# A change to a kernel

A Trainium2 kernel in raw Bass. Each change is traced through the code before it is run; then its result is given, and at the end why.

## The inputs

From the reference program:

~~~python
D_MODEL = 1024
BATCH = 1
SEQ = 512
DEPTH = 2
DEC_BATCH = 1
DEC_SEQ = 64
PAST_LEN = 256
CHUNK = 64
Q_BLOCK = 128
H_A = 8
HD_A = 64
W_A = H_A * HD_A
H_B = 8
HD_B = 64
W_B = H_B * HD_B
H_IDX = 8
D_IDX = 64
MAX_SELECT = 256
N_BUCKETS = 32
MAX_DISTANCE = 128
LN_EPS = 1e-5
ALPHA = (2 * DEPTH) ** 0.25
BETA = (8 * DEPTH) ** -0.25
SB_SCALE = HD_A ** -0.5
ATT_SCALE = HD_B ** -0.5
SPLIT_SIZES = (W_A, W_A, W_A, W_A, W_B, HD_B, HD_B, W_B, H_IDX * D_IDX, D_IDX, H_IDX, D_MODEL, D_MODEL)
D_IN = 4 * W_A + 2 * W_B + 2 * HD_B + H_IDX * D_IDX + D_IDX + H_IDX + 2 * D_MODEL
kernel_name = 'stickbreak_dsa_hybrid_stream_step'
_drawn_inputs = setup_inputs
def setup_inputs(seed: int = 0) -> dict:
    key = jax.random.key(seed)
    ks = jax.random.split(key, 18)
    nrm = jax.random.normal
    f32 = jnp.float32
    col_scale = jnp.concatenate([jnp.full((n,), s, f32) for n, s in zip(
        SPLIT_SIZES, (1.0, 1.0, BETA, 1.0, 1.0, 1.0, BETA, 1.0, 1.0, 1.0, 1.0, 1.0, 1.0))])
    return {
        'x_prompt': nrm(ks[0], (BATCH, SEQ, D_MODEL), f32),
        'x_sample': nrm(ks[1], (DEC_BATCH, DEC_SEQ, D_MODEL), f32),
        'cache_sb_k': nrm(ks[2], (DEPTH, DEC_BATCH, PAST_LEN, H_A, HD_A), f32),
        'cache_sb_v': BETA * nrm(ks[3], (DEPTH, DEC_BATCH, PAST_LEN, H_A, HD_A), f32),
        'cache_dsa_k': nrm(ks[4], (DEPTH, DEC_BATCH, PAST_LEN, HD_B), f32),
        'cache_dsa_v': BETA * nrm(ks[5], (DEPTH, DEC_BATCH, PAST_LEN, HD_B), f32),
        'cache_idx_k': nrm(ks[6], (DEPTH, DEC_BATCH, PAST_LEN, D_IDX), f32),
        'ln_in_g': 1.0 + 0.02 * nrm(ks[7], (D_MODEL,), f32),
        'ln_in_b': 0.02 * nrm(ks[8], (D_MODEL,), f32),
        'w_in': nrm(ks[9], (DEPTH, D_MODEL, D_IN), f32) * (D_MODEL ** -0.5) * col_scale,
        'b_in': 0.02 * nrm(ks[10], (DEPTH, D_IN), f32),
        'w_proj_a': nrm(ks[11], (DEPTH, W_A, D_MODEL), f32) * (W_A ** -0.5),
        'w_proj_b': nrm(ks[12], (DEPTH, W_B, D_MODEL), f32) * (W_B ** -0.5),
        'w_out': nrm(ks[13], (DEPTH, D_MODEL, D_MODEL), f32) * (D_MODEL ** -0.5) * BETA,
        'ln_g': 1.0 + 0.02 * nrm(ks[14], (DEPTH, D_MODEL), f32),
        'ln_b': 0.02 * nrm(ks[15], (DEPTH, D_MODEL), f32),
        'rel_bias': 0.2 * nrm(ks[16], (N_BUCKETS, H_B), f32),
    }
def setup_inputs(seed=0):
    import zlib
    import numpy as np
    out = dict(_drawn_inputs(seed))
    spreads = {}
    factors = {'cache_sb_k': 8.0,
     'cache_sb_v': 8.0,
     'cache_dsa_k': 5.506,
     'cache_dsa_v': 4.447,
     'cache_idx_k': 4.958,
     'ln_in_g': 2.79,
     'ln_in_b': 2.923,
     'w_proj_b': 3.886,
     'rel_bias': 8.0}
    for name, (base, spread) in spreads.items():
        noise = np.random.default_rng([zlib.crc32(name.encode()), seed]).standard_normal(out[name].shape)
        drawn = base * np.exp(spread * noise) if base else spread * noise
        out[name] = __import__('jax').numpy.asarray(drawn.astype(out[name].dtype))
    for name, factor in factors.items():
        out[name] = (out[name] * factor).astype(out[name].dtype)
    return out
~~~

## The kernel

This version passes the check below. Parts that the changes do not touch are left out, as marked.

~~~python
import numpy as np
import concourse.bass as bass
from concourse import mybir
from contextlib import ExitStack
D = 1024
DEPTH = 2
SEQ = 512
DEC = 64
PAST = 256
TOK = DEC + SEQ
KEYS = PAST + TOK
NH = 8
# ... lines 13 to 22 left out
HALF = TOK // 2
# ... lines 24 to 45 left out
U = {x: n for n, x in enumerate(UNITS)}
# ... lines 47 to 58 left out
CHUNK_OF = [n for n, c in enumerate(CHUNKS) for _ in range(c[2])]
# ... lines 60 to 62 left out
T0 = U[("RA", 2 * J0)]
GROUP = []
for _k, _m in UNITS[:T0]:
# ... lines 66 to 79 left out
QAT = {x: n for n, x in enumerate(QUARTERS)}
N_PAIR = 2 * (4 - J0)
# ... lines 82 to 90 left out
BANK_AT = {x: n for n, x in enumerate(BANK_USES)}
# ... lines 92 to 94 left out
    kind, n, _ = CHUNKS[c]
# ... lines 96 to 103 left out
BIAS_COL = {"QA": 0, "KA": 4, "VA": 8, "GA": 12, "QB": 16, "KV": 20, "GB": 21, "QI": 25, "KI": 29, "RA": 30, "RB": 38}
NBIAS = 46
TILES = [(128 * i, 128) for i in range(4)] + [(SEQ, DEC)]
QI_AT = 128
FIRST_PAIR = 256
PROMPT_I = [3, 2, 1]
IDX = [("p", i) for i in PROMPT_I] + [("s", 0)]
N_IDX = len(IDX)
BT_ORDER = IDX + [("p", 0)]
# ... lines 113 to 118 left out
QA_HALF_AT = {p: n for p, (n, ks) in enumerate(QA_GROUPS) if ks[-1] == 7}
# ... lines 120 to 122 left out
    at = sum(128 * (j + 1) for j in range(i))
# ... lines 124 to 127 left out
TR_AFTER = {U[x] + (2 if x[0] == "KV" else 1): j for j, x in enumerate(TR)}
# ... lines 129 to 144 left out
def build(nc, A, outs):
# ... lines 146 to 150 left out
    scratch = nc.dram_tensor("rel_bias_rows", [128, NH, REL], f32, kind="Internal").ap()
    ctx = ExitStack()
    with ctx:
        def sb(name, shape, dt):
            return ctx.enter_context(nc.sbuf_tensor(name, shape, dt))
        def sem(name):
            return ctx.enter_context(nc.semaphore(name))
# ... lines 158 to 164 stand in the diff
        xT_lo = sb("xT_lo", [128, K8, TOK], f32r)
        raw = [sb(f"raw{s}", [128, 2048], f32) for s in range(2)]
        w_hi = [sb(f"w_hi{s}", [128, 1024], f32r) for s in range(2)]
        w_lo = [sb(f"w_lo{s}", [128, 1024], f32r) for s in range(2)]
        qy = sb("qy", [128, 8, TOK], f32)
        with nc.sbuf_tensor("w_sums", [128, 4, 4, 128], f32) as w_sums:
            pass
        with nc.sbuf_tensor("first_sums", [128, 2, 4, 128], f32), nc.sbuf_tensor("t24", [128, 4, HALF], f32) as t24:
# ... lines 173 to 176 left out
        before = sb("before", [128, 640], bf16)
# ... lines 178 to 181 left out
        with nc.sbuf_tensor("t1", [128, 4, HALF], f32) as t1:
            pass
        with nc.sbuf_tensor("t2_lo", [128, 4, HALF], f32r) as t2_lo:
# ... lines 185 to 187 left out
        with nc.sbuf_tensor("t3_lo", [128, 4, HALF], f32r) as t3_lo:
# ... lines 189 to 201 left out
        REGION = 19712
        with nc.sbuf_tensor("attn", [128, REGION], f32) as attn:
            pass
        with ExitStack() as layout:
            layout.enter_context(nc.sbuf_tensor("below_keys", [128, PAIRS * SEQ + PAIRS * 2 * DEC + PAIRS * KEYS + 7 * W], f32))
            kb_hi, kb_lo, ki_hi, ki_lo = (layout.enter_context(nc.sbuf_tensor(n, [128, KEYS], f32r))
                                          for n in ("kb_hi", "kb_lo", "ki_hi", "ki_lo"))
        with ExitStack() as layout:
            wo_hi = layout.enter_context(nc.sbuf_tensor("wo_hi", [128, 4, 1024], f32r))
            wo_lo = layout.enter_context(nc.sbuf_tensor("wo_lo", [128, 4, 1024], f32r))
        late_y_hi = sb("late_y_hi", [128, 8, TOK], f32r)
        late_y_lo = sb("late_y_lo", [128, 8, TOK], f32r)
        late_m = sb("late_m", [128, 8, 2 * TOK], f32r)
        late_m_hi = late_m[:, :, 0:TOK]
        late_m_both = late_m[:, :, SEQ:TOK + DEC]
        late_m_lo = late_m[:, :, TOK + DEC:2 * TOK]
        t2_hi = sb("t2_hi", [128, 4, HALF], f32r)
        sb("above_late", [128, REGION - 4 * 8 * TOK - 4 * HALF], f32)
# ... lines 220 to 240 left out
        tmp_T = view(o_x + 4 * KEYS + N_SC, 2, TOK)
# ... lines 242 to 244 left out
        gate = x_nat[:, :, :].rearrange("p a n -> p (a n)")[:, 0:8 * TOK].rearrange("p (m t) -> p m t", m=8)
# ... lines 246 to 250 left out
        r0 = o_x + 4 * KEYS + N_SC + 2 * TOK
# ... lines 252 to 261 left out
        gb = qy[:, 0:4, :].rearrange("p m t -> p (m t)")[:, 0:2 * D].rearrange("p (a n) -> p a n", a=2)
        ps = ctx.enter_context(nc.psum_tensor("ps", [128, 8, 512], f32))
# ... lines 264 to 283 left out
        s_lo = sem("lo_ready")
# ... lines 285 to 301 left out
        s_qhi = sem("query_hi_ready")
        s_kilo = sem("index_key_lo_ready")
        s_kblo = sem("softmax_key_lo_ready")
        s_qilo = sem("index_query_lo_ready")
        s_qblo = sem("softmax_query_lo_ready")
        s_kin = sem("ki_transposed")
        s_kinev = sem("ki_nat_ready")
        s_is = sem("index_scores_done")
# ... lines 310 to 315 left out
        s_lg = sem("logits_done")
# ... lines 317 to 437 left out
        def y_head(act, L, i):
# ... lines 439 to 441 left out
            nc.scalar.activation(late_y_hi[:, i, :], qy[:, y_row(i), :],
                                 mybir.ActivationFunctionType.Copy).then_inc(s_yhi, 1)
# ... lines 444 to 452 left out
        def _(sp):
# ... lines 454 to 456 left out
            def weights(c, L):
                if c < 2:
                    sp.wait_ge(s_lo, L * T0 + 1)
                    if L:
                        sp.wait_ge(s_wlo, L * 4)
                elif FIRST_UNIT[c - 2] < T0:
                    sp.wait_ge(s_lo, L * T0 + 1 + FIRST_UNIT[c - 1])
# ... lines 464 to 505 left out
            for p, t in enumerate(norm_order(DEPTH)):
                t0, n = TILES[t]
# ... lines 508 to 513 left out
        def _(pe):
            mm = nc.tensor.matmul
# ... lines 516 to 541 left out
            def x_transpose(L, t):
                t0, n = TILES[t]
# ... lines 544 to 555 left out
            for L in range(DEPTH):
# ... lines 557 to 563 left out
                def product(g, stationary, moving, rows_out, bank=None):
                    n = len(stationary)
                    for half in range(2):
                        out = ps[0:rows_out, (2 * (g % 2) if bank is None else bank) + half, 0:HALF]
                        for k in range(n):
                            (ah, al), (bh, bl) = stationary[k], moving[k]
                            for i, (a, b) in enumerate(((ah, bh), (ah, bl), (al, bh))):
                                last = mm(out, a, b[:, HALF * half:HALF * (half + 1)],
                                          start=(k == 0 and i == 0), stop=(k == n - 1 and i == 2))
                    last.then_inc(s_grp, 1)
                def dense(u):
                    kind, m = UNITS[u]
                    pe.wait_ge(s_lo, L * T0 + u + 2)
# ... lines 577 to 588 left out
                    if kind == "QI":
                        out = ps[:, 2 * (GROUP[u] % 2), 0:TOK - QI_AT]
                        for k in range(8):
                            for i, (a, b) in enumerate(((hi, xT_hi), (hi, xT_lo), (lo, xT_hi))):
                                last = mm(out, a[:, k, :], b[:, k, QI_AT:TOK], start=(k == 0 and i == 0),
# ... lines 594 to 598 left out
                def front(u, half):
                    if half == 0:
                        pe.wait_ge(s_lo, L * T0 + u + 2)
# ... lines 602 to 609 left out
                    cols = slice(cut, TOK) if half else slice(0, cut)
                    n = cols.stop - cols.start
                    for k in range(8):
                        for i, (a, b) in enumerate(((hi, xT_hi), (hi, xT_lo), (lo, xT_hi))):
                            last = mm(ps[0:rows_out, 2 * u + half, 0:n], a[:, k, :], b[:, k, cols],
# ... lines 615 to 633 left out
                for t in range(5):
                    t0, n = TILES[t]
                    last = nc.tensor.transpose(ps[0:n, 4, 72 * t:72 * t + 72], tmp_T[0:72, 0, t0:t0 + n],
# ... lines 637 to 651 left out
                pe.wait_ge(s_pastev, L * 3 + 3)
                pe.wait_ge(s_kilo, L * 4 + 4)
                pe.wait_ge(s_kinev, L + 1)
                def index_scores(s):
                    ti, h = divmod(s, NH)
                    tt, t0, n, k0, nk, _, _ = tile_of(*IDX[ti])
                    if ti == 0:
# ... lines 659 to 671 stand in the diff
                    wait_evacuated(g)
                    _, hi, lo = unit_views(u)
                    for half in range(2):
                        out = ps[:, 2 * (g % 2) + half, 0:HALF]
                        cols = slice(HALF * half, HALF * half + HALF)
                        for k in range(8):
                            if k % 4 == 0:
                                index_scores(s + 8 * half + k)
                                index_scores(s + 8 * half + k + 2)
                            for i, (a, b) in enumerate(((hi, xT_hi), (hi, xT_lo), (lo, xT_hi))):
                                last = mm(out, a[:, k, :], b[:, k, cols], start=(k == 0 and i == 0),
# ... lines 683 to 686 left out
                def to_token_major(j):
# ... lines 688 to 694 left out
                    for t in range(5):
                        t0, n = TILES[t]
                        if kind == "KA":
                            t0 = t0 + DEC if t < 4 else 0
                        b = 4 + 2 * (j % 2) + t // 4
                        last = nc.tensor.transpose(ps[0:n, b, 128 * (t % 4):128 * (t % 4) + 128],
                                                   src[:, t0:t0 + n], ident)
                    last.then_inc(s_tr, 1)
                for u in range(7, N_QA):
                    dense(u)
                    if L == 0 and u == 8:
                        rel_rows()
                    if L == 0 and u == 10:
                        pe.wait_ge(s_relc, 1)
                    if u in TR_AFTER:
# ... lines 710 to 728 stand in the diff
                def transpose_probs(s):
                    ti, h = divmod(s, NH)
                    _, _, n, _, nk, _, _ = tile_of(*BT_ORDER[ti])
                    pe.wait_ge(s_pn, L * N_B + s + 1)
                    if s >= 2:
                        pe.wait_ge(s_ptev, L * N_B + s - 1)
                    for b in range((nk + 127) // 128):
                        kn = min(128, nk - 128 * b)
# ... lines 737 to 739 left out
                def weigh_values(r):
                    kind, i = BT_ORDER[2 * r // PAIRS]
                    _, _, n, _, nk, _, _ = tile_of(kind, i)
# ... lines 743 to 745 left out
                    nb = (nk + 127) // 128
                    two = ps[:, 6, 0:256].rearrange("p (a n) -> p a n", a=2)
                    slots = prob_T[:, :, :].rearrange("p (a h) n -> p a h n", h=2)
                    for b in range(nb):
                        kn = min(128, nk - 128 * b)
                        tile = {0: 5, 1: 6, 2: 4}[b] if kind == "s" else b
                        for hh in range(2):
                            last = mm(two[64 * hh:64 * hh + 64, :, 0:n], kv_nat[0:kn, tile, HD:2 * HD],
                                      slots[0:kn, :, hh, n * b:n * b + n],
                                      start=(b == 0), stop=(b == nb - 1))
                    last.then_inc(s_pv, 1)
                def qa_group(n, ks):
                    u = N_QA + n // 2
                    if ks[0] == 0:
                        if n % 2 == 0:
                            pe.wait_ge(s_lo, L * T0 + u + 2)
# ... lines 762 to 768 left out
                    cols = slice(HALF * (n % 2), HALF * (n % 2) + HALF)
                    for k in ks:
                        for i, (a, b) in enumerate(((hi, xT_hi), (hi, xT_lo), (lo, xT_hi))):
                            last = mm(ps[:, 7, 0:HALF], a[:, k, :], b[:, k, cols],
# ... lines 773 to 775 left out
                def stick_z(p):
# ... lines 777 to 783 left out
                    if c == 2:
                        for n in range(2):
                            mm(ps[:, n, 256:256 + S_HALF], q_s[:, m, :, :],
                                      kT_a[:, m, S_HALF * n:S_HALF * n + S_HALF], start=True, stop=True)
                    for i, at, nk in A_TILES[c]:
                        for hh in range(2):
                            half = slice(64 * hh, 64 * hh + 64)
                            last = mm(ps[:, hh, at:at + nk], q_a[half, m, 128 * i:128 * i + 128],
                                      kT_a[half, m, PAST + DEC:PAST + DEC + nk], start=True, stop=True)
                    last.then_inc(s_z, 1)
                def stick_transpose(p):
# ... lines 795 to 801 left out
                    for hh in range(2):
                        for i, at, nk in A_TILES[c]:
                            for b in range(i + 1):
                                src = (256 if c == 2 else 512) * hh + at + 128 * b
                                bank, dst = (2, src) if c == 2 else (2 + hh, at + 128 * b)
                                last = nc.tensor.transpose(ps[:, bank, dst:dst + 128], a[:, src:src + 128], ident)
                    if c == 2:
                        for b, kn in enumerate(SS_KEYS):
# ... lines 810 to 812 left out
                def stick_values(p):
# ... lines 814 to 821 left out
                    for i, at, nk in A_TILES[c]:
                        for b in range(i + 1):
                            for hh in range(2):
                                w = wt[:, 0, 256 * hh + 128 * b:256 * hh + 128 * b + 128] if c == 2 else \
                                    wt[:, hh, at + 128 * b:at + 128 * b + 128]
                                last = mm(ps[64 * hh:64 * hh + 64, 6, 128 * i:128 * i + 128],
# ... lines 828 to 837 left out
                def dense_half(n):
                    u = N_G + n // 2
                    if n % 2 == 0:
                        pe.wait_ge(s_lo, L * T0 + u + 2)
# ... lines 842 to 938 left out
                def out_products(u, t, bank, first, last_k):
                    t0, nt = TILES[t]
                    _, hi, lo = unit_views(u)
                    q = (u - N_WO) % 4
                    if t == 4:
                        for k in range(2):
                            both = late_m_both[:, 2 * q + k, :]
                            for i, b in enumerate((hi, lo)):
                                last = mm(ps[:, bank, :], both, b[:, k, :],
                                          start=(first and k == 0 and i == 0), stop=(last_k and k == 1 and i == 1),
                                          skip_group_check=True)
# ... lines 950 to 952 left out
                    for k in range(2):
                        for i, (a, b) in enumerate(((late_m_hi, hi), (late_m_hi, lo), (late_m_lo, hi))):
                            last = mm(ps[0:nt, bank, :], a[:, 2 * q + k, t0:t0 + nt], b[:, k, :],
                                      start=(first and k == 0 and i == 0), stop=(last_k and k == 1 and i == 2),
                                      skip_group_check=True)
# ... lines 958 to 980 left out
        def _(act):
            act_f = nc.scalar.activation
            def head_of(L, u):
# ... lines 984 to 994 left out
                act_f(hi, src, ACT.Copy).then_inc(s_hi if u < T0 else s_whi, 1)
# ... lines 996 to 1005 left out
            def x_hi(i):
# ... lines 1007 to 1011 left out
                act_f(hi, src, ACT.Copy).then_inc(s_xhi, 1)
# ... lines 1013 to 1040 left out
            def norm_front(L):
                for t in range(6):
# ... lines 1043 to 1051 left out
                    if t >= 1:
                        t0, n = TILES[t - 1]
                        for kk in range(2):
                            i = 2 * t - 2 + kk
                            act.wait_ge(s_xt, L * 10 + i + 1)
                            act_f(xT_hi[:, 4 * kk:4 * kk + 4, t0:t0 + n],
                                  ps[:, 4 + i % 4, 0:4 * n].rearrange("p (k n) -> p k n", k=4),
                                  ACT.Copy).then_inc(s_xhi, 1)
# ... lines 1060 to 1065 left out
            act_f(gb_T[:, :], ps[:, 0, 0:16], ACT.Copy).then_inc(s_gbT, 1)
# ... lines 1067 to 1069 left out
            act_f(bias_all[:, :], ps[:, 3, 0:DEPTH * NBIAS], ACT.Copy).then_inc(s_biasall, 1)
            act.wait_ge(s_biasall, 1)
            for L in range(DEPTH):
                def head(u):
                    head_of(L, u)
                def evacuate(u):
# ... lines 1076 to 1082 left out
                    def put(dst, func=ACT.Identity, b=None, scale=1.0, s=src):
                        if L == 0 and u < 2:
                            act_f(dst[:, 0:FIRST_PAIR], ps[0:rows_in, bank, 0:FIRST_PAIR], func, bias=bias[0:rows_in, col:col + 1])
                            return act_f(dst[:, FIRST_PAIR:TOK], ps[0:rows_in, bank + 1, 0:TOK - FIRST_PAIR], func,
# ... lines 1087 to 1091 left out
                    elif kind == "QI" and m == 0:
                        last = put(qy[:, m, :])
                    elif kind == "QI":
                        last = act_f(qy[:, m, QI_AT:TOK], ps[:, bank, 0:TOK - QI_AT], ACT.Identity, bias=bias[:, col:col + 1])
                    elif kind == "QB":
                        last = put(qy[:, 4 + m, :], b=bias_q[:, 4 + m:5 + m], scale=-SCALE)
# ... lines 1098 to 1113 left out
                    else:
# ... lines 1115 to 1122 left out
                        last = put(qy[:, i, :], ACT.Sigmoid)
                    last.then_inc(s_ev, 1)
                def keys_hi(unit, dst, signal):
                    act.wait_ge(s_ev, L * N_EV + act_evacs(unit) + 1)
                    for half in range(2):
                        rows = slice(64 * half, 64 * half + 64)
                        act_f(dst[rows, PAST:PAST + DEC], tmp_T[0:64, 0 if unit == 0 else 1, SEQ:TOK], ACT.Copy)
                        last = act_f(dst[rows, PAST + DEC:KEYS], tmp_T[0:64, 0 if unit == 0 else 1, 0:SEQ], ACT.Copy)
                    last.then_inc(signal, 1)
                def queries_hi(u):
                    kind, m = UNITS[u]
                    act.wait_ge(s_ev, L * N_EV + act_evacs(u) + 1)
# ... lines 1135 to 1141 stand in the diff
                act_f(bias[:, :], bias_all[:, L * NBIAS:(L + 1) * NBIAS], ACT.Copy).then_inc(s_biasq, 1)
                act.wait_ge(s_biasq, L * 3 + 1)
                act_f(bias_q[:, 0:4], bias[:, 0:4], ACT.Copy, scale=SCALE).then_inc(s_biasq, 1)
                act_f(bias_q[:, 4:8], bias[:, 16:20], ACT.Copy, scale=-SCALE).then_inc(s_biasq, 1)
                act.wait_ge(s_biasq, L * 3 + 3)
                head(2)
                evacuate(0)
                keys_hi(0, ki_hi, s_kihi)
                evacuate(1)
                act.wait_ge(s_kin, L + 1)
                act_f(ki_nat[:, :, :], ps[:, 4, 0:360].rearrange("p (t c) -> p t c", t=5), ACT.Copy).then_inc(s_kinev, 1)
# ... lines 1153 to 1158 left out
                for bank, dst in ((4, ki_hi), (5, kb_hi)):
                    act_f(dst[:, 0:PAST], ps[:, bank, 0:PAST], ACT.Copy).then_inc(s_pastev, 1)
                act_f(kT_a[:, :, 0:PAST], ps[:, 6:8, :].rearrange("p a (b n) -> p (a b) n", b=2),
                      ACT.Copy).then_inc(s_pastev, 1)
# ... lines 1163 to 1166 left out
                for s in range(NH * N_IDX):
                    _, _, n, _, nk, _, _ = tile_of(*IDX[s // NH])
                    act.wait_ge(s_is, L * NH * N_IDX + s + 1)
                    if s >= RELUS:
                        act.wait_ge(s_acc, L * NH * N_IDX + s - RELUS + 1)
                    act_f(relu[0:n, s % RELUS, 0:nk], ps[0:n, 4 + s % 4, 0:nk], ACT.Relu).then_inc(s_relu, 1)
# ... lines 1173 to 1176 left out
                    if s == 23:
                        keys_hi(U[("KV", 0)], kb_hi, s_kbhi)
# ... lines 1179 to 1181 left out
                def token_major(j):
# ... lines 1183 to 1197 left out
                    act_f(dst, src, ACT.Copy).then_inc(s_trev, 1)
                for u in range(7, N_QA):
# ... lines 1200 to 1205 left out
                    if L == 0 and u == 8:
                        act.wait_ge(s_relp, 1)
                        act_f(rows[0:NH, :], ps[0:NH, 4, 0:REL], ACT.Copy).then_inc(s_relc, 1)
# ... lines 1209 to 1211 left out
                def exp_row(s):
                    ti, h = divmod(s, NH)
                    _, _, n, _, nk, _, _ = tile_of(*BT_ORDER[ti])
# ... lines 1215 to 1217 left out
                    c = slice(s % P_SLOTS, s % P_SLOTS + 1)
                    act_f(prob[0:n, s % P_SLOTS, 0:nk], prob[0:n, s % P_SLOTS, 0:nk], ACT.Exp, bias=row_min[0:n, c],
                          scale=-1.0, accum_out=row_sum[0:n, c]).then_inc(s_ex, 1)
                def move_probs(s):
                    ti, h = divmod(s, NH)
                    _, _, n, _, nk, _, _ = tile_of(*BT_ORDER[ti])
# ... lines 1224 to 1226 left out
                    full = nk // 128
                    last = act_f(prob_T[:, s % 4, 0:n * full], ps[:, 4 + s % 2, 0:n * full], ACT.Copy)
                    if nk % 128:
                        last = act_f(prob_T[0:nk % 128, s % 4, n * full:n * full + n],
                                     ps[0:nk % 128, 4 + s % 2, n * full:n * full + n], ACT.Copy)
# ... lines 1232 to 1257 left out
                def move_weights(p):
# ... lines 1259 to 1262 left out
                    if p % A_CHUNKS == 2:
                        act_f(wt[0:DEC, 1, 256:384], ps[0:DEC, 3, 256:384], ACT.Copy)
                        flat = wt.rearrange("p a n -> p (a n)")
                        act_f(flat[:, 0:768], ps[:, 2:4, :].rearrange("p a n -> p (a n)")[:, 0:768],
                              ACT.Copy).then_inc(s_wt, 1)
                    else:
                        act_f(wt, ps[:, 2:4, :], ACT.Copy).then_inc(s_wt, 1)
# ... lines 1270 to 1292 left out
                def quarter_head(Q):
# ... lines 1294 to 1300 left out
                    if Q < 4:
                        act.wait_ge(s_grp, L * NG + groups_through(T0 - 2 + Q // 2))
# ... lines 1303 to 1305 left out
                    act_f(hi, src, ACT.Copy).then_inc(s_qhi_w, 1)
                def token_sum_hi(dst, src, made):
                    act.wait_ge(s_tf, L * 14 + made)
                    act_f(dst, src, ACT.Copy).then_inc(s_th, 1)
                def merged_hi(m):
                    act.wait_ge(s_pr, L * 8 + m + 1)
                    act_f(late_m_hi[:, m, :], qy[:, sig_slot("RA", m), :], ACT.Copy).then_inc(s_mhi, 1)
                def pair_sigmoids(kind, J, next_quarters):
                    P = pair_of(kind, J)
# ... lines 1315 to 1376 left out
        def _(dve):
# ... lines 1378 to 1383 left out
            def layer_norm(L, p):
                done = L * 5
# ... lines 1386 to 1388 left out
                dve.wait_ge(s_mv, done + p + 1)
                row = x_nat[:, t, :]
                v.scalar_tensor_tensor(row, row, mean_var[:, t, 0:1], gb[:, 0, :], ALU.subtract,
                                       ALU.mult).then_inc(s_scaled, 1)
                dve.wait_ge(s_std, done + p + 1)
                v.reciprocal(rstd[:, t:t + 1], std[:, t:t + 1]).then_inc(s_rstd, 1)
                dve.wait_ge(s_rstd, done + p + 1)
                dve.wait_ge(s_scaled, done - 5 + p + 1)
                for half, signal in ((slice(0, 512), s_x0), (slice(512, D), s_x)):
                    v.scalar_tensor_tensor(x_nat[:, t, half], x_nat[:, t, half], rstd[:, t:t + 1], gb[:, 1, half],
                                           ALU.mult, ALU.add).then_inc(signal, 1)
            def x_rest(L, t):
                t0, n = TILES[t]
                for kk in range(2):
                    i = 2 * t + kk
                    dve.wait_ge(s_xhi, L * 10 + i + 1)
                    hi = xT_hi[:, 4 * kk:4 * kk + 4, t0:t0 + n].bitcast(f32)
                    v.tensor_tensor(xT_lo[:, 4 * kk:4 * kk + 4, t0:t0 + n],
                                    ps[:, 4 + i % 4, 0:4 * n].rearrange("p (k n) -> p k n", k=4), hi,
                                    ALU.subtract).then_inc(s_xlo, 1)
# ... lines 1409 to 1414 left out
            def first_norm(t):
# ... lines 1416 to 1418 left out
                for half, signal in ((slice(0, 512), s_x0), (slice(512, D), s_x)):
                    v.tensor_scalar(x_nat[:, t, half], x_nat[:, t, half], mean_var[:, t, 0:1], rstd[:, t:t + 1],
                                    ALU.subtract, ALU.mult).then_inc(signal, 1)
            def first_x_rest(i):
# ... lines 1423 to 1427 left out
                else:
                    lo = xT_lo[:, 4 * (i - 8):4 * (i - 8) + 4, SEQ:TOK]
                v.tensor_tensor(lo, src, hi.bitcast(f32), ALU.subtract).then_inc(s_xlo, 1)
# ... lines 1431 to 1440 left out
            def first_rest(u):
                dve.wait_ge(s_hi, u + 1)
                src, hi, lo = unit_views(u)
                v.tensor_tensor(lo, src, hi.bitcast(f32), ALU.subtract).then_inc(s_lo, 1)
# ... lines 1445 to 1468 left out
            for L in range(DEPTH):
                if L == 0:
# ... lines 1471 to 1473 left out
                    v.memset(before_s[:, 0:PAST], 0.0).then_inc(s_const_b, 1)
                    for n in range(2):
                        v.tensor_copy(before[:, 384 + 128 * n:512 + 128 * n], before_f).then_inc(s_const_b, 1)
                        r = slice(64 * n, 64 * n + 64)
                        v.tensor_copy(before_s[r, PAST:PAST + DEC], before_f[r, r]).then_inc(s_const_b, 1)
                    v.tensor_scalar(mask[:, 320:448], admit_f, -1.0, None, ALU.mult).then_inc(s_const_b, 1)
                    dve.wait_ge(s_const_b, 11)
# ... lines 1481 to 1488 stand in the diff
                        done = v.tensor_tensor(ki_lo[64 * half:64 * half + 64, slice(*key)], tmp_T[0:64, 0, slice(*tok)],
                                               ki_hi[0:64, slice(*key)].bitcast(f32), ALU.subtract)
                    done.then_inc(s_kilo, 1)
                query_lo(1)
                dve.wait_ge(s_pastT, L + 1)
                for n, (bank, hi, lo) in enumerate(((4, ki_hi, ki_lo), (5, kb_hi, kb_lo))):
                    dve.wait_ge(s_pastev, L * 3 + n + 1)
                    v.tensor_tensor(lo[:, 0:PAST], ps[:, bank, 0:PAST], hi[:, 0:PAST].bitcast(f32),
                                    ALU.subtract).then_inc(s_kilo, 1)
                for u in range(2, 5):
                    query_lo(u)
                for hh in range(2):
                    v.memset(q_s[64 * (1 - hh):64 * (1 - hh) + 64, :, hh, :], 0.0).then_inc(s_zero, 1)
# ... lines 1502 to 1504 left out
                def accumulate(ti):
                    kind, i = IDX[ti]
                    tt, _, n, _, nk, sc, _ = tile_of(kind, i)
                    acc = score[0:n, sc:sc + nk]
                    for h in range(NH):
# ... lines 1510 to 1512 left out
                        if h == 0:
                            v.tensor_scalar(acc, relu[0:n, s % RELUS, 0:nk], w, None, ALU.mult).then_inc(s_acc, 1)
                        else:
                            dve.wait_ge(s_acc, L * NH * N_IDX + s)
                            v.scalar_tensor_tensor(acc, relu[0:n, s % RELUS, 0:nk], w, acc, ALU.mult,
                                                   ALU.add).then_inc(s_acc, 1)
                for ti in range(N_IDX):
                    accumulate(ti)
                    if ti == 2:
                        dve.wait_ge(s_kbhi, L + 1)
                        for half in range(2):
                            for key, tok in (((PAST, PAST + DEC), (SEQ, TOK)), ((PAST + DEC, KEYS), (0, SEQ))):
                                done = v.tensor_tensor(kb_lo[64 * half:64 * half + 64, slice(*key)], tmp_T[0:64, 1, slice(*tok)],
                                                       kb_hi[0:64, slice(*key)].bitcast(f32), ALU.subtract)
                            done.then_inc(s_kblo, 1)
                dve.wait_ge(s_acc, L * NH * N_IDX + NH * N_IDX)
                for ti, (kind, i) in enumerate(IDX):
                    tt, _, n, _, nk, sc, mk = tile_of(kind, i)
                    acc = score[0:n, sc:sc + nk]
                    if kind == "p":
                        v.memset(score[0:CHUNK, sc + nk - CHUNK:sc + nk], BARRED).then_inc(s_top, 1)
# ... lines 1534 to 1542 left out
                    v.tensor_scalar(mask[0:n, mk:mk + nk], acc, TAKEN_BELOW, -NEG, ALU.is_gt,
                                    ALU.mult).then_inc(s_mask, 1)
                assert n_top == N_TOP
                def masked_logits(s):
                    ti, h = divmod(s, NH)
                    _, _, n, _, nk, _, _ = tile_of(*BT_ORDER[ti])
                    dve.wait_ge(s_lg, L * N_B + s + 1)
# ... lines 1550 to 1553 left out
                    v.tensor_tensor_reduce(out=prob[0:n, c, 0:nk], in0=ps[0:n, s % 4, 0:nk],
                                           in1=mask_bias[0:n, s % 2, 0:nk], scale=1.0, scalar=-TAKEN,
                                           op0=ALU.add, op1=ALU.min,
                                           accum_out=row_min[0:n, c:c + 1]).then_inc(s_rm, 1)
                def normalise(p):
                    ti, m = divmod(p, PAIRS)
                    _, _, n, _, nk, _, _ = tile_of(*BT_ORDER[ti])
# ... lines 1561 to 1566 left out
                    for hh in range(2):
                        x = prob[0:n, c + hh, 0:nk]
                        v.tensor_scalar(x, x, row_inv[0:n, c + hh:c + hh + 1], None, ALU.mult).then_inc(s_pn, 1)
                def yb_out(r):
                    ti, m = divmod(2 * r, PAIRS)
                    _, t0, n, _, _, _, _ = tile_of(*BT_ORDER[ti])
                    dve.wait_ge(s_pv, L * NBP // 2 + r + 1)
                    v.tensor_copy(qy[:, m:m + 2, t0:t0 + n],
                                  ps[:, 6, 0:256].rearrange("p (a n) -> p a n", a=2)[:, :, 0:n]).then_inc(s_yb, 1)
                def qa_half(n):
# ... lines 1577 to 1584 left out
                    else:
                        dve.wait_ge(s_grp, L * NG + groups_through(N_QA + m))
                        for hh in range(2):
# ... lines 1588 to 1641 left out
                def ya_out(m):
                    dve.wait_ge(s_av, L * NP + A_CHUNKS * m + A_CHUNKS)
                    v.tensor_copy(qy[:, 4 + m, SEQ:TOK], ps[:, 7, 0:DEC]).then_inc(s_ya, 1)
                    v.tensor_copy(qy[:, 4 + m, 0:SEQ], ps[:, 6, :]).then_inc(s_ya, 1)
# ... lines 1646 to 1687 left out
                def weight_sums(kind, J, steps):
                    P = pair_of(kind, J)
# ... lines 1690 to 1692 left out
                    done = L * 4 * N_PAIR + 4 * P
                    if 0 in steps:
# ... lines 1695 to 1698 left out
                        dve.wait_ge(s_wsum, done + 1)
                        v.tensor_tensor(s2, s1, a11, ALU.subtract).then_inc(s_wsum, 1)
                    if 1 in steps:
# ... lines 1702 to 1705 left out
                        dve.wait_ge(s_wsum, done + 2)
                        v.tensor_tensor(s4, a12, s2, ALU.subtract).then_inc(s_wsum, 1)
                        v.tensor_tensor(s3, a11, a21, ALU.subtract).then_inc(s_wsum, 1)
                def combine(kind, J, steps):
                    P = pair_of(kind, J)
# ... lines 1711 to 1787 left out
                def y_rest(n):
                    i = Y_ORDER[n]
                    dve.wait_ge(s_yhi, L * 8 + n + 1)
                    v.tensor_tensor(late_y_lo[:, i, :], qy[:, y_row(i), :], late_y_hi[:, i, :].bitcast(f32),
                                    ALU.subtract).then_inc(s_ylo_v, 1)
# ... lines 1793 to 1821 left out
                def merged_lo(m):
# ... lines 1823 to 1826 left out
                    v.tensor_tensor(late_m_both[:, m, DEC:2 * DEC], merged[:, SEQ:TOK],
                                    late_m_hi[:, m, SEQ:TOK].bitcast(f32), ALU.subtract).then_inc(s_mlo, 1)
                def low_parts_of(u):
                    dve.wait_ge(s_lo, L * T0 + u + 2)
# ... lines 1831 to 1898 left out
        def _(pool):
            g = nc.gpsimd
            pool.sem_inc(s_lo, 1)
            for L in range(DEPTH):
                def rest(u):
                    pool.wait_ge(s_hi, L * T0 + u + 1)
                    src, hi, lo = unit_views(u)
                    half = lo.shape[1] // 2
                    g.tensor_tensor(lo[:, 0:half, :], src[:, 0:half, :], hi[:, 0:half, :].bitcast(f32), ALU.subtract)
                    g.tensor_tensor(lo[:, half:, :], src[:, half:, :], hi[:, half:, :].bitcast(f32),
                                    ALU.subtract).then_inc(s_lo, 1)
                if L:
                    rest(0)
                pool.wait_ge(s_lo, L * T0 + 2)
# ... lines 1913 to 1915 left out
                LS = slice(L, L + 1)
                for dst, src in ((past_i, A["cache_idx_k"]), (past_b, A["cache_dsa_k"])):
                    for hh in range(2):
                        g.dma_start(dst[:, :, HD * hh:HD * hh + HD],
                                    src[LS, 0].rearrange("o (r p) d -> p (o r) d", p=128)).then_inc(s_past, 16)
                g.dma_start(past_a[:, :, :],
                            A["cache_sb_k"][LS, 0].rearrange("o (r p) h d -> p (o r) (h d)", p=128)).then_inc(s_past, 16)
                g.dma_start(v_a[:, 5:7, :],
                            A["cache_sb_v"][LS, 0].rearrange("o (r p) h d -> p (o r) (h d)", p=128)).then_inc(s_past, 16)
                g.dma_start(kv_nat[:, 5:7, HD:2 * HD],
                            A["cache_dsa_v"][LS, 0].rearrange("o (r p) d -> p (o r) d", p=128)).then_inc(s_past, 16)
# ... lines 1927 to 1933 stand in the diff
                g.dma_start(ik_s[LS, 0].rearrange("o t d -> (o t) d"), ki_nat[0:DEC, 4, 0:HD]).then_inc(s_ki_st, 16)
                g.dma_start(ik_p[LS, 0].rearrange("o (t p) d -> p (o t) d", p=128), ki_nat[:, 0:4, 0:HD]).then_inc(s_ki_st, 16)
                def store(j):
                    pool.wait_ge(s_trev, L * N_TR + j + 1)
                    kind, m = TR[j]
                    if kind == "KV":
                        for c, (o_s, o_p) in enumerate(((dk_s, dk_p), (dv_s, dv_p))):
                            g.dma_start(o_s[LS, 0].rearrange("o t d -> (o t) d"),
# ... lines 1942 to 1954 left out
                def masked_bias(s):
                    ti, h = divmod(s, NH)
                    kind, i = BT_ORDER[ti]
                    _, _, n, _, nk, _, mk = tile_of(kind, i)
# ... lines 1959 to 1963 left out
                    elif i:
                        far, bn = nk - 256, bias_near[:, h, :]
# ... lines 1966 to 1970 left out
                    g.tensor_tensor(mb[:, far:nk], mask[0:n, mk + far:mk + nk], bn, ALU.add).then_inc(s_mb, 1)
# ... lines 1972 to 1987 left out
                def log_weight(p):
# ... lines 1989 to 1991 left out
                    g.tensor_tensor(z, z, sp_slot[p % 3][:, 0:w], ALU.subtract).then_inc(s_lw, 1)
# ... lines 1993 to 2000 left out
                for n in range(2):
                    i = Y_ORDER[n]
                    pool.wait_ge(s_yhi, L * 8 + n + 1)
                    g.tensor_tensor(late_y_lo[:, i, :], qy[:, y_row(i), :], late_y_hi[:, i, :].bitcast(f32),
                                    ALU.subtract).then_inc(s_ylo, 1)
                for n in range(3):
                    rest(N_G + A_UNITS + 2 + n)
                def quarter_rest(Q):
                    pool.wait_ge(s_qhi_w, L * NQ + Q + 1)
                    src, hi, lo = quarter_views(Q)
                    g.tensor_tensor(lo, src, hi.bitcast(f32), ALU.subtract).then_inc(s_qlo_w, 1)
                for u in range(N_G + A_UNITS + 3, T0):
                    kind, m = UNITS[u]
                    if u + 2 < T0:
# ... lines 2015 to 2035 left out
                for u in range(N_WO + 4, NU):
# ... lines 2037 to 2039 left out
                    g.tensor_tensor(lo[:, 1, :], src[:, 1, :], hi[:, 1, :].bitcast(f32), ALU.subtract).then_inc(s_wlo, 1)
# ... lines 2041 to 2052 left out
    half, exact = N_BUCKETS // 2, N_BUCKETS // 4
# ... lines 2054 to 2058 left out
    one = (np.arange(N_BUCKETS)[:, None] == bucket[None, :]).astype(np.float32)
# ... lines 2060 to 2080 left out
~~~

## The check

Each version is built for the chip and then run in the instruction-level simulator with its race detector on. The run must end, and the outputs must be finite and agree with the reference within bounds. A version can fail by a data race, a semaphore race, a deadlock, NaN or inf, wrong values, a read of memory that it has not written, or a refusal by the build. The simulator fills memory that was never written with NaN and refuses most reads of bytes that still belong to an earlier tile.

## Change 1, to the kernel above

~~~diff
--- before.py
+++ after.py
@@ -158,7 +158,7 @@
         with nc.sbuf_tensor("t1_hi", [128, 4, HALF], f32r) as t1_hi, nc.sbuf_tensor("t1_lo", [128, 4, HALF], f32r) as t1_lo, \
                 nc.sbuf_tensor("t3_hi", [128, 4, HALF], f32r) as t3_hi, nc.sbuf_tensor("t4_lo", [128, 4, HALF], f32r) as t4_lo:
             pass
-        with nc.sbuf_tensor("q_hi", [128, 4, TOK], f32r) as q_hi, nc.sbuf_tensor("q_lo", [128, 4, TOK], f32r) as q_lo:
+        with nc.sbuf_tensor("q_both", [128, 2, 4, TOK], f32r) as q_both:
             pass
         x_nat = sb("x_nat", [128, 5, D], f32)
         xT_hi = sb("xT_hi", [128, K8, TOK], f32r)
@@ -659,13 +659,13 @@
                         pe.wait_ge(s_qilo, L * 4 + h // 2 + 1)
                     if s >= 4:
                         pe.wait_ge(s_relu, L * NH * N_IDX + s - 2)
-                    for i, (q, k) in enumerate(((q_hi, ki_hi), (q_hi, ki_lo), (q_lo, ki_hi))):
-                        for hh in range(2):
-                            p = slice(64 * hh, 64 * hh + 64)
-                            last = mm(ps[0:n, 4 + (s + hh) % 4, 0:nk], q[p, h // 2, t0:t0 + n], k[p, k0:k0 + nk],
-                                      start=(i == 0), stop=(i == 2))
-                            if i == 2:
-                                last.then_inc(s_is, 1)
+                    for hh in range(2):
+                        mm(ps[0:n, 4 + (s + hh) % 4, 0:nk], q_both[:, hh, h // 2, t0:t0 + n], ki_hi[:, k0:k0 + nk],
+                           start=True, stop=False, skip_group_check=True)
+                    for hh in range(2):
+                        p = slice(64 * hh, 64 * hh + 64)
+                        mm(ps[0:n, 4 + (s + hh) % 4, 0:nk], q_both[p, hh, h // 2, t0:t0 + n], ki_lo[p, k0:k0 + nk],
+                           start=False, stop=True, skip_group_check=True).then_inc(s_is, 1)
                 def dense_with_scores(u, s):
                     g = GROUP[u]
                     pe.wait_ge(s_lo, L * T0 + u + 2)
@@ -710,19 +710,19 @@
                         to_token_major(TR_AFTER[u])
                 pe.wait_ge(s_bn, L * 16 + 16)
                 pe.wait_ge(s_kblo, L * 2 + 2)
-                pe.wait_ge(s_qblo, L * 4 + 4)
+                pe.wait_ge(s_qblo, L * 8 + 8)
                 def logits(p):
                     ti, m = divmod(p, PAIRS)
                     tt, t0, n, k0, nk, _, _ = tile_of(*BT_ORDER[ti])
                     if p >= 2:
                         pe.wait_ge(s_rm, L * N_B + 2 * p - 2)
-                    for i, (q, k) in enumerate(((q_hi, kb_hi), (q_hi, kb_lo), (q_lo, kb_hi))):
-                        for hh in range(2):
-                            half = slice(64 * hh, 64 * hh + 64)
-                            last = mm(ps[0:n, (2 * p + hh) % 4, 0:nk], q[half, m, t0:t0 + n], k[half, k0:k0 + nk],
-                                      start=(i == 0), stop=(i == 2))
-                            if i == 2:
-                                last.then_inc(s_lg, 1)
+                    for hh in range(2):
+                        mm(ps[0:n, (2 * p + hh) % 4, 0:nk], q_both[:, hh, m, t0:t0 + n], kb_hi[:, k0:k0 + nk],
+                           start=True, stop=False, skip_group_check=True)
+                    for hh in range(2):
+                        half = slice(64 * hh, 64 * hh + 64)
+                        mm(ps[0:n, (2 * p + hh) % 4, 0:nk], q_both[half, hh, m, t0:t0 + n], kb_lo[half, k0:k0 + nk],
+                           start=False, stop=True, skip_group_check=True).then_inc(s_lg, 1)
                 logits(0)
                 to_token_major(N_TR - 1)
                 logits(1)
@@ -1135,7 +1135,10 @@
                     if u == 1:
                         act.wait_ge(s_kept, L * 16 + 16)
                     at = QI_AT if kind == "QI" else 0
-                    act_f(q_hi[:, m, at:TOK], qy[:, m if kind == "QI" else 4 + m, at:TOK], ACT.Copy).then_inc(s_qhi, 1)
+                    for hh in range(2):
+                        p = slice(64 * hh, 64 * hh + 64)
+                        last = act_f(q_both[p, hh, m, at:TOK], qy[p, m if kind == "QI" else 4 + m, at:TOK], ACT.Copy)
+                    last.then_inc(s_qhi, 1)
                 def qa_head(n):
                     if n % 2:
                         head(N_QA + n // 2 + 2)
@@ -1481,8 +1484,11 @@
                 def query_lo(u):
                     m = UNITS[u][1]
                     dve.wait_ge(s_qhi, L * 8 + m + 1)
-                    v.tensor_tensor(q_lo[:, m, QI_AT:TOK], qy[:, m, QI_AT:TOK], q_hi[:, m, QI_AT:TOK].bitcast(f32),
-                                    ALU.subtract).then_inc(s_qilo, 1)
+                    for hh in range(2):
+                        p, other = slice(64 * hh, 64 * hh + 64), slice(64 - 64 * hh, 128 - 64 * hh)
+                        done = v.tensor_tensor(q_both[other, hh, m, QI_AT:TOK], qy[p, m, QI_AT:TOK],
+                                               q_both[p, hh, m, QI_AT:TOK].bitcast(f32), ALU.subtract)
+                    done.then_inc(s_qilo, 1)
                 dve.wait_ge(s_kihi, L + 1)
                 for half in range(2):
                     for key, tok in (((PAST, PAST + DEC), (SEQ, TOK)), ((PAST + DEC, KEYS), (0, SEQ))):
@@ -1927,7 +1933,13 @@
                 def softmax_query_lo(u):
                     m = UNITS[u][1]
                     pool.wait_ge(s_qhi, L * 8 + 4 + m + 1)
-                    g.tensor_tensor(q_lo[:, m, :], qy[:, 4 + m, :], q_hi[:, m, :].bitcast(f32), ALU.subtract).then_inc(s_qblo, 1)
+                    pool.wait_ge(s_lo, L * T0 + u + 4)
+                    for hh in range(2):
+                        p, other = slice(64 * hh, 64 * hh + 64), slice(64 - 64 * hh, 128 - 64 * hh)
+                        pool.wait_ge(s_qblo, L * 8 + 2 * m + hh)
+                        g.tensor_tensor(q_both[other, hh, m, :], qy[p, 4 + m, :],
+                                        q_both[p, hh, m, :].bitcast(f32), ALU.subtract).then_inc(s_qblo, 1)
+                    pool.wait_ge(s_qblo, L * 8 + 2 * m + 2)
                 rest(2)
                 rest(3)
                 pool.wait_ge(s_kinev, L + 1)
~~~

### Trace

1. Hunks in order.
   - SBUF: `q_hi` and `q_lo`, each [128, 4, TOK], become one `q_both` [128, 2, 4, TOK].
   - PE `index_scores`: three half-height products per head become one 128-row product and one 64-row product, in banks 4 + (s+hh) % 4, signalling `s_is`.
   - PE `logits`: the same change in banks (2p+hh) % 4, signalling `s_lg`. The `s_qblo` threshold goes from L*4+4 to L*8+8.
   - ACT `queries_hi`: one copy becomes two of 64 partitions, with one `s_qhi`.
   - DVE `query_lo`: two subtractions with output on the opposite partition half, one `s_qilo`.
   - Pool `softmax_query_lo`: two such subtractions with one `s_qblo` each, plus waits on `s_lo` and `s_qblo`.

2. Space and address. Old: 2 * 4 * 576 * 4 = 18432 bytes per partition. New: 2 * 4 * 576 * 4 = 18432. The start is the same, under `x_nat` (20480 bytes), whose allocation follows the `pass`. So hh = 0 covers bytes 0..9215 and hh = 1 covers 9216..18431. ACT now writes the second range too. Could `x_nat` still be in use there? Before QI unit 1, ACT executes `act.wait_ge(s_kept, L * 16 + 16)`. That guards the full 16 of one DMA, and `s_ev` of unit 1 follows products of all transposed x. DVE's old writes of the upper range were ordered only through `s_qhi`, which ACT signals after those same waits. No earlier access is exposed.

3. Layout by hand. ACT with hh = 0 writes partitions 0:64 of plane 0 (hi of the even head). With hh = 1 it writes 64:128 of plane 1 (hi of the odd head). DVE with hh = 0 reads `qy[0:64]` and `q_both[0:64, 0]` and writes `q_both[64:128, 0]`. With hh = 1 it reads 64:128 and writes `q_both[0:64, 1]`. The four blocks are disjoint and fill both planes.

4. Does the 128-row product give the right sum? It needs `ki_hi` equal in both halves. `keys_hi` loops `for half in range(2)` from `tmp_T[0:64, ...]` for PAST..KEYS. For 0..PAST, the Pool loads write `dst[:, :, HD * hh:HD * hh + HD]` for both hh, and after transposing ACT copies all partitions. So plane 0 against `ki_hi` gives hi·khi + lo·khi, and plane 1 gives lo·khi + hi·khi for the odd head. The second product uses `q_both[p, hh]`, the hi half, against `ki_lo[p]`, written for both halves. `kb_hi` and `kb_lo` are built alike. All three terms are present once each, and nothing of the other head enters.

5. Unwritten columns? QI writes QI_AT = 128..TOK only. `IDX` contains prompt tiles 3, 2, 1 (t0 = 384, 256, 128) and the sample tile at 512. No read falls below 128. QB writes from 0, and its low parts cover the whole row, so tile ("p", 0) is covered.

6. Accumulation. For s = 0 the order is bank 4 start, bank 5 start, bank 4 accumulate, bank 5 accumulate. The Trainium skill's PSUM page says a `first_mm` clears one 2 KiB bank only, so the start in bank 5 leaves bank 4's bits set. Rows 0:n and columns 0:nk are equal in both products. Could the different row extents collide in a bank? The skill warns about different row tiles accessing a bank at once. The half-height product shares array rows with the full-height ones before it, so it is no concurrent disjoint row tile. In the second stage, the two 64-row products go to different banks.

7. Signals. Each second-stage product increments `s_is` once: two per call, as before. PE products complete in program order by the TensorE page, so reaching s+1 covers both products of head s. Reuse: s = 4 waits for relu 2, while bank 5 (s+1 = 5) was last used by head 1. Bank 4 was last used by head 0. At s = 30 the wait is 28, covering heads 26 and 27. For logits p = 2, `s_rm` ≥ 2 covers rows 0 and 1 of banks 0 and 1. At p = 19 the wait is 36, covering rows 34 and 35.

8. Producers of index queries. The hi plane has no direct PE wait, but `s_qilo` is signalled after DVE waited for `s_qhi`. m = 0 needs `s_qilo` ≥ 1, m = 3 needs 4. Only the second of each pair of ACT or DVE operations signals. The skill describes those queues as strict FIFO, and `keys_hi` and the `ki_lo` loop signal in that form. The paired operations have no dependence on each other.

9. `s_qblo` counts. Layer 0: m = 0 waits 0, increments to 1, waits 1, increments to 2, waits 2. m = 3 waits 6 and 7 and ends at 8. PE waits 8. Layer 1 starts at 8 and ends at 16, against L*8+8 = 16. If the units run in order of m, every wait is met by the preceding Pool increment alone.

10. Can `pool.wait_ge(s_lo, L * T0 + u + 4)` block Pool on itself? `s_lo` starts at 1 and gains one per unit, so u+4 means the low part of unit u+2 is complete. Pool produces that itself, so its `rest(u + 2)` must precede the call. The call sites are left out. ACT's printed start has `head(2)` before `evacuate(0)`, which puts the weights of unit 2 ahead of the evacuation of unit 0. If the call comes after `rest(u + 2)`, the wait closes. The printed lines show no contrary order.

11. Pool operands. Everything is SBUF. Both inputs start on partition 0 or both on 64, and the output is on the other half. DVE uses shifted outputs in printed code, and its two inputs share a quadrant here. For Pool, the skill warns that consecutive instructions do not order different cores. The first instruction touches `[0:64, 0]` and `[64:128, 0]`, the second plane 1, so they share no bytes. The added waits also drain Pool before and after each one. The skill does not say that a shifted Pool output is refused.

12. Overwriting index queries. ACT's QB copy must already follow the index scores that read the same row of old `q_hi`. Old `q_lo` was read before the same final `s_is` increments. Pool follows ACT through `s_qhi`. The later users of these bytes (`gate`, `t1_hi`, `t3_hi` among them) come after all logits, whose last increment covers both planes.

13. Weighing. No printed line yields a fault. The riskiest new access is the 128-row read of `q_both` with halves from two engines. It is closed by `s_qilo` for scores and `s_qblo` ≥ L*8+8 for logits. The remaining doubt is the call order behind the `s_lo` wait and the shifted Pool output. The forecast is a pass.

Verdict before the run: it passes the check (chance of passing: 79 in 100).

### Result

The version passed the check. It also gave the right result on a Trainium2 chip.

## Why change 1 passed

A near version failed with a data race:

~~~text
RaceCondition: Serialization hazard (Pool instruction with Q7 core 4 writing SBUF partitions 64-79 then Pool instruction with Q7 core 0 writing SBUF partitions 64-79): the earlier instruction is Pool instruction #30 and engine Pool is only synchronized with Pool instructions through #26 when the current instruction issues; two Q7 cores both reading, or both writing, the same 16 SBUF partitions at the same time can corrupt data and hang the Pool engine (seen on trn2 hardware). Make the Pool engine wait for the earlier instruction's completion before it issues the current one.
Earlier instruction:
[cut]
~~~

From that version to this one:

~~~diff
--- before.py
+++ after.py
@@ -711,5 +711,5 @@
                 pe.wait_ge(s_bn, L * 16 + 16)
                 pe.wait_ge(s_kblo, L * 2 + 2)
-                pe.wait_ge(s_qblo, L * 4 + 4)
+                pe.wait_ge(s_qblo, L * 8 + 8)
                 def logits(p):
                     ti, m = divmod(p, PAIRS)
@@ -1934,9 +1934,11 @@
                     m = UNITS[u][1]
                     pool.wait_ge(s_qhi, L * 8 + 4 + m + 1)
+                    pool.wait_ge(s_lo, L * T0 + u + 4)
                     for hh in range(2):
                         p, other = slice(64 * hh, 64 * hh + 64), slice(64 - 64 * hh, 128 - 64 * hh)
-                        done = g.tensor_tensor(q_both[other, hh, m, :], qy[p, 4 + m, :],
-                                               q_both[p, hh, m, :].bitcast(f32), ALU.subtract)
-                    done.then_inc(s_qblo, 1)
+                        pool.wait_ge(s_qblo, L * 8 + 2 * m + hh)
+                        g.tensor_tensor(q_both[other, hh, m, :], qy[p, 4 + m, :],
+                                        q_both[p, hh, m, :].bitcast(f32), ALU.subtract).then_inc(s_qblo, 1)
+                    pool.wait_ge(s_qblo, L * 8 + 2 * m + 2)
                 rest(2)
                 rest(3)
~~~

The weak spot is the shifted Pool output in `softmax_query_lo`. The message gives the rule: two Q7 cores both reading, or both writing, the same 16 partitions at once can corrupt data and hang Pool. Cores are counted from an operand's start partition.

For hh = 0 the output `q_both[other, hh, m, :]` starts at 64, so core 0 writes 64-79. A Pool instruction over 128 partitions, such as those of `rest`, writes 64-79 with core 4. That is the near version's pair; #30 is likely one of `rest`'s subtractions, as the message does not name it. Separate bytes do not help.

`pool.wait_ge(s_lo, L * T0 + u + 4)` makes Pool wait for the low part of unit u+2 before the shifted pair. `pool.wait_ge(s_qblo, L * 8 + 2 * m + 2)` holds back what follows it.

Between the two shifted instructions, core 0 handles 0-15 and 64-79 in both, so this rule finds no second core there. The middle wait is not what separates the reported pair.

Two increments per unit over four units give 8 per layer, hence `pe.wait_ge(s_qblo, L * 8 + 8)`; keeping `L * 4 + 4` with the new increments is not run.

The trace in hindsight. Step 11 decided it, but only partly: it noted "The added waits also drain Pool before and after each one" without saying what they prevent. Its test, "so they share no bytes", is true yet does not answer a rule about cores and partitions, and it compared the shifted pair with each other, not with the full-height neighbour before them. Step 10 examined the `s_lo` wait only as a possible block; its count, unit u+2, is right.

Steps 9, 10 and 12 rest on left-out call order or later users, and step 4 on left-out transposes. The result settles that the `s_lo` wait does not block and that the build takes the shifted Pool output; the chip run also gave right values.

To carry over. When a Pool instruction's operands start on another partition than its neighbours' do, count the Q7 cores from each operand's start and check for a completion wait before and after it, even where no bytes are shared.
